# A change to a kernel

A Trainium2 kernel in raw Bass. Each change is traced through the code before it is run; then its result is given, and at the end why.

## The inputs

From the reference program:

~~~python
D_MODEL = 2048
BATCH = 1
SEQ = 256
DEPTH = 1
N_META = 16
EPS = 1e-6
HG_HEADS = 8
HG_KDIM = 128
HG_VDIM = 128
HG_WIDTH_K = HG_HEADS * HG_KDIM
HG_WIDTH_V = HG_HEADS * HG_VDIM
HG_CHUNK = 64
AT_HEADS = 8
AT_HDIM = 128
AT_WIDTH = AT_HEADS * AT_HDIM
IDX_HEADS = 16
IDX_HDIM = 64
IDX_TOPK_MAX = 256
Q_BLOCK = 128
D_FF = 5632
CONV_W = 3
IN_SIZES = (HG_WIDTH_K, HG_WIDTH_K, HG_WIDTH_V, HG_WIDTH_V,
            AT_WIDTH, AT_WIDTH, AT_WIDTH,
            IDX_HEADS * IDX_HDIM, IDX_HDIM, IDX_HEADS,
            D_MODEL, D_MODEL)
D_IN = sum(IN_SIZES)
kernel_name = "hgrn2_dsa_gated_hybrid_block"
_drawn_inputs = setup_inputs
def setup_inputs(seed: int = 0) -> dict:
    key = jax.random.key(seed)
    ks = jax.random.split(key, 20)
    nrm = jax.random.normal
    f32 = jnp.float32
    def gain(k, shape):
        return 1.0 + 0.02 * nrm(k, shape, f32)
    return {
        "x": nrm(ks[0], (BATCH, SEQ, D_MODEL), f32),
        "meta_tokens": nrm(ks[1], (N_META, D_MODEL), f32),
        "attn_norm_w": gain(ks[2], (DEPTH, D_MODEL)),
        "w_in": nrm(ks[3], (DEPTH, D_MODEL, D_IN), f32) * D_MODEL ** -0.5,
        "hgrn_lb_logits": 0.5 * nrm(ks[4], (DEPTH + 1, HG_WIDTH_K), f32),
        "hgrn_norm_w": gain(ks[5], (DEPTH, HG_VDIM)),
        "idx_k_norm_w": gain(ks[6], (DEPTH, IDX_HDIM)),
        "w_branch_hgrn": nrm(ks[7], (DEPTH, HG_WIDTH_V, D_MODEL), f32) * HG_WIDTH_V ** -0.5,
        "w_branch_dsa": nrm(ks[8], (DEPTH, AT_WIDTH, D_MODEL), f32) * AT_WIDTH ** -0.5,
        "w_out": nrm(ks[9], (DEPTH, D_MODEL, D_MODEL), f32) * D_MODEL ** -0.5,
        "ffn_norm_w": gain(ks[10], (DEPTH, D_MODEL)),
        "w_ffn_gate": nrm(ks[11], (DEPTH, D_MODEL, D_FF), f32) * D_MODEL ** -0.5,
        "w_ffn_up": nrm(ks[12], (DEPTH, D_MODEL, D_FF), f32) * D_MODEL ** -0.5,
        "ffn_conv_w": nrm(ks[13], (DEPTH, CONV_W, D_FF), f32) * CONV_W ** -0.5,
        "ffn_conv_b": 0.01 * nrm(ks[14], (DEPTH, D_FF), f32),
        "w_ffn_down": nrm(ks[15], (DEPTH, D_FF, D_MODEL), f32) * D_FF ** -0.5,
        "final_norm_w": gain(ks[16], (D_MODEL,)),
    }
def setup_inputs(seed=0):
    import zlib
    import numpy as np
    out = dict(_drawn_inputs(seed))
    spreads = {}
    factors = {'attn_norm_w': 2.87,
     'hgrn_lb_logits': 2.773,
     'hgrn_norm_w': 6.902,
     'idx_k_norm_w': 3.861,
     'ffn_norm_w': 3.937,
     'ffn_conv_b': 28.5,
     'final_norm_w': 8.42}
    for name, (base, spread) in spreads.items():
        noise = np.random.default_rng([zlib.crc32(name.encode()), seed]).standard_normal(out[name].shape)
        drawn = base * np.exp(spread * noise) if base else spread * noise
        out[name] = __import__('jax').numpy.asarray(drawn.astype(out[name].dtype))
    for name, factor in factors.items():
        out[name] = (out[name] * factor).astype(out[name].dtype)
    return out
~~~

## The kernel

This version passes the check below. Parts that the changes do not touch are left out, as marked.

~~~python
from contextlib import ExitStack
import concourse.bass as bass
from concourse import mybir
F32 = mybir.dt.float32
F32R = mybir.dt.float32r
ACT = mybir.ActivationFunctionType
ALU = mybir.AluOpType
AX = mybir.AxisListType
ds = bass.ds
P = 128
D = 2048
KT = D // P
META, SEQ = 16, 256
T = META + SEQ
T0 = META - 2
TQ = T - T0
HEADS = 8
FF = 5632
FT = FF // P
FH = FT // 2
CH = 16
IDXH = 16
TOPK = 64
EPS = 1e-6
SCALE = float(P) ** -0.5
BIG = 2.0 ** 100
FUTURE = -2.0 ** 126
TAKEN = -2.0 ** 127
KEYS = 64 + IDXH
EARLY = 7
U_KI = 0
U_IQ = U_KI + 2
U_QFI = U_IQ + 8
U_GATE = U_QFI + 24
U_ATT = U_GATE + 32
U_G = U_ATT + 24
U_MERGE = U_G + 8
U_OUT = U_MERGE + 16
U_FF = U_OUT + 16
U_DOWN = U_FF + 2 * FH
U_FF2 = U_DOWN + FH
U_DOWN2 = U_FF2 + 2 * FH
U_END = U_DOWN2 + FH
C_HQ, C_HG, C_AQ, C_IQ, C_IK, C_IW, C_GA, C_GB = 0, 3072, 4096, 7168, 8192, 8256, 8272, 10320
V_ATTN, V_FFN, V_LB0, V_LB1, V_HGN, V_IDXK, V_CB = 0, 16, 32, 40, 48, 49, 50
V_A = 94
V_C0, V_C1, V_B = 0, 44, 88
V_C2, V_C = 0, 44
LEVELS = 8
TURN_AT = (21, 22, 23, 24, 25, 27, 28, 29)
OUTPUT_AT = (22, 23, 24, 25, 27, 28, 29, 30)
END = META + P
ZB = HEADS * T * 4
class Steps:
    def __init__(self, sem):
        self.sem, self.base, self.per, self.i, self.j = sem, 0, 0, None, 0
    def enter(self, i, per):
        self.base, self.i, self.per, self.j = self.base + self.j, i, per, 0
    def leave(self, times):
        assert self.j == self.per, (self.j, self.per)
        self.base, self.i, self.j = self.base + self.per * times, None, 0
    def value(self):
        return self.base + self.j if self.i is None else self.i * self.per + (self.base + self.j)
    def link(self, eng, ins):
        ins.then_inc(self.sem, 1)
        self.j += 1
        eng.wait_ge(self.sem, self.value())
def hybrid_block(nc, x, meta_tokens, attn_norm_w, w_in, hgrn_lb_logits, hgrn_norm_w, idx_k_norm_w,
# ... lines 69 to 71 left out
    with ctx:
        SLAB = 212832
        ctx.enter_context(nc.sbuf_tensor("slab", [P, SLAB // 4], F32))
        ORIGIN = 16512
        def at(name, offset, shape, dt=F32):
            size = 4
            for n in shape[1:]:
                size *= n
            assert offset + size <= SLAB, (name, offset + size)
            return nc.alloc_sbuf_tensor_at(name, shape, dt, offset=ORIGIN + offset, align_bytes=8)
# ... lines 82 to 87 left out
        UA = 98304
# ... lines 89 to 92 left out
        R = [133120 + ZB * j for j in range(9)]
        m_hi = at("m_hi", R[0], [P, KT, TQ], F32R)
        m_lo = at("m_lo", R[0] + 16512, [P, KT, TQ], F32R)
        BIAS = R[8] + 64
        STG = R[8] + 2304
        CON = STG + 4112
# ... lines 99 to 106 left out
        z_q, z_k = z_qf[:, 0:HEADS, :], z_qf[:, HEADS:2 * HEADS, :]
# ... lines 108 to 119 left out
        ki = at("ki", R[7] + 6592, [P, T])
        xs = [at(f"xs{a}", R[5 + a], [P, 2, HEADS, P]) for a in range(2)]
        xq_all = at("xq_all", R[5], [P, HEADS, SEQ])
        k_meta = at("k_meta", R[5] + 8192, [P, HEADS, CH])
# ... lines 124 to 148 left out
        HRES = R[0] + 2 * FH * SEQ * 4
# ... lines 150 to 178 left out
        rstat = at("rstat", CON + 2304, [P, 8])
        iw_tok = at("iw_tok", CON + 2336, [P, 2, IDXH])
        pairs_meta = at("pairs_meta", CON + 2464, [P, HEADS, 2, CH])
        ps = [ctx.enter_context(nc.psum_tensor(f"ps{i}", [P, 512], F32)) for i in range(8)]
        gate_spill = nc.dram_tensor("gate_spill", (P, 2 * KT, TQ), F32).ap()
        h_spill = nc.dram_tensor("h_spill", (SEQ, D), F32).ap()
        def sem(name):
            return ctx.enter_context(nc.semaphore(name))
# ... lines 187 to 206 left out
        key_lo = sem("key_lo")
        meta_turned = sem("meta_turned")
        meta_weighted = sem("meta_weighted")
        meta_rounded = sem("meta_rounded")
        x_sum = sem("x_sum")
        x_rstd = sem("x_rstd")
        x_std = sem("x_std")
        x_diag = sem("x_diag")
        x_spread = sem("x_spread")
        x_rs_ready = sem("x_rs_ready")
        x_turned = sem("x_turned")
        uh_ready = sem("uh_ready")
        ul_ready = sem("ul_ready")
        norm_turned = sem("norm_turned")
        norm_ready = sem("norm_ready")
        vec_turned = sem("vec_turned")
        vec_ready = sem("vec_ready")
        lb_diff = sem("lb_diff")
        lb_exp = sem("lb_exp")
        key_sq = sem("key_sq")
        key_sum = sem("key_sum")
        key_std = sem("key_std")
        key_ready = sem("key_ready")
        iw_ready = sem("iw_ready")
        iq_staged = sem("iq_staged")
        scored = sem("scored")
        relu_done = sem("relu_done")
        score_added = sem("score_added")
        score_masked = sem("score_masked")
        chosen = sem("chosen")
        bias_ready = sem("bias_ready")
        sig_ready = sem("sig_ready")
        forget_ready = sem("forget_ready")
        log_ready = sem("log_ready")
        masks_made = sem("masks_made")
        intra_zeroed = sem("intra_zeroed")
        span_ready = sem("span_ready")
        decay_ready = sem("decay_ready")
        x_made = sem("x_made")
        summed = sem("summed")
        gram_done = sem("gram_done")
        gram_taken = sem("gram_taken")
        top_taken = sem("top_taken")
        diag_done = sem("diag_done")
        diag_taken = sem("diag_taken")
        meta_span = sem("meta_span")
        meta_decay = sem("meta_decay")
        meta_made = sem("meta_made")
        all_decay = sem("all_decay")
        xq_ready = sem("xq_ready")
        meta_done = sem("meta_done")
        pm_done = sem("pm_done")
        meta_taken = sem("meta_taken")
        vm_done = sem("vm_done")
        hv_turned = sem("hv_turned")
        hv_copied = sem("hv_copied")
        o_made = sem("o_made")
        o_out = sem("o_out")
        spilled = [sem("spilled0"), sem("spilled1")]
        qkv_staged = sem("qkv_staged")
        v_turned = sem("v_turned")
        logits = sem("logits")
        v_copied = sem("v_copied")
        max_ready = sem("max_ready")
        exp_done = sem("exp_done")
        p_ready = sem("p_ready")
        p_turned = sem("p_turned")
        p_copied = sem("p_copied")
        pv_done = sem("pv_done")
        ya_hi_ready = sem("ya_hi_ready")
        ya_ready = sem("ya_ready")
        o_sq_ready = sem("o_sq_ready")
        o_sum = sem("o_sum")
# ... lines 280 to 333 left out
        N_PANELS = U_END // 2
        split = (U_DOWN // 2 + FH // 4, U_DOWN2 // 2 + FH // 4)
        loads = [2 if U_MERGE <= 2 * p < U_OUT or p in split else 1 for p in range(N_PANELS)]
        landed_by = [16 * sum(loads[p % 2:p + 1:2]) for p in range(N_PANELS)]
        def x_bank(k):
            return ps[(k % EARLY + 4) % 7]
        def x_part(n):
            if n <= EARLY:
                return n - 1, x_bank(n - 1)[:, 0:P], slice(META, END)
            if n <= 2 * EARLY:
                return n - EARLY - 1, x_bank(n - EARLY - 1)[:, 2 * P:3 * P], slice(END, T)
            return n - EARLY - 1, x_bank(n - EARLY - 1)[:, 0:2 * P], slice(META, T)
        def down_at(j, i):
            q = 4 * (j // 2) + i
            return q // FH, q % FH
        def down_bank(half, chunk, u, t):
            return 4 * ((chunk + half + 1) % 2) + 2 * t + u
        def chunk_cols(c, t, u):
            return h_tok[c][:, t, :].rearrange("p (g u c) -> p u g c", u=2, c=P)[:, u, :, :]
        @block.sync
        def _(sp):
            def vector(tile, row, src, n, done):
                sp.dma_start(vec_rows[row:row + n, tile, :], src.rearrange("a (r c) -> (a r) c", c=P)).then_inc(done, 16)
# ... lines 357 to 364 left out
            def load(p, slot, source):
                sp.wait_ge(lo_ready, 2 * p - 2)
                sp.dma_start(raw[slot][:], source).then_inc(landed[slot], 16)
            def columns(first, count, source, c0):
                with sp.Fori(0, count // 2) as i:
                    for b in range(2):
                        load(2 * i + (first + b), (first + b) % 2, source[:, :, ds(512 * i + (c0 + 256 * b), 256)])
# ... lines 372 to 423 left out
        def _(pool):
# ... lines 425 to 442 left out
            with pool.Fori(1, 4) as i:
                for j in range(2):
                    pool.wait_ge(scored, 4 * i + (2 * j - 2))
                    pool.tensor_copy(iq_st[j][:], iq[:, ds(2 * i + j, 1), 2:TQ].rearrange("p a t -> p (a t)"))\
                        .then_inc(iq_staged, 1)
            pool.wait_ge(score_added, IDXH + 2)
            for t in range(2):
                w = END + P * t
# ... lines 451 to 459 left out
            def keep_where(tile, pattern, base, cm, last=False):
                ins = pool.affine_select(out=tile, in_=tile, compare_op=ALU.is_ge, fill=0.0, base=base,
                                         pattern=pattern, channel_multiplier=cm)
                if last:
                    ins.then_inc(masks_made, 1)
                else:
                    steps.link(pool, ins)
# ... lines 467 to 483 left out
            def stage_head(h):
                for n, t0 in enumerate((T0, 0, 0)):
                    pool.tensor_copy(qkv_st[:, n, t0:T], z_att[:, ds(h + 8 * n, 1), t0:T].rearrange("p a t -> p (a t)"))\
                        .then_inc(qkv_staged, 1)
# ... lines 488 to 497 left out
            def gate_pair(n, slot):
                pool.dma_start(gates[slot][:], gate_spill[:, :, :].rearrange("p (g k) t -> p g k t", g=2)
                               [:, :, n, :]).then_inc(gate_in[slot], 16)
            def scale_gates(slot, count):
                pool.wait_ge(gate_in[slot], count)
                pool.tensor_tensor(gates[slot][:], gates[slot][:],
                                   x_rs[:, T0:T].rearrange("p (a t) -> p a t", a=1).to_broadcast([P, 2, TQ]), ALU.mult)\
                    .then_inc(gate_scaled, 1)
# ... lines 506 to 517 left out
            def x_quad(q):
                for a in range(4):
                    for k in range(4):
                        pool.dma_start(x_sh[q % 2][32 * a:32 * a + 32, k, :].rearrange("j (b i) -> j b i", i=32),
                                       x_blocks[a, :, 4 * q + k, :, :]).then_inc(x_sh_in[q % 2], 16)
            def squares(n, tile, last=False):
                pool.wait_ge(out_free, n + 3)
                src = h_res[:, tile, :].rearrange("p a t -> p (a t)")
                ins = pool.tensor_tensor(h_sq[:], src, src, ALU.mult)
                if last:
                    ins.then_inc(ssq_ready, 1)
                else:
                    steps.link(pool, ins)
                    steps.link(pool, pool.tensor_tensor(ssq[:], ssq[:], h_sq[:], ALU.add))
# ... lines 532 to 558 left out
        def _(pe):
            mm = nc.tensor.matmul
            def products(acc, s, ks, mov_hi, mov_lo, wk=None, first=0, last=KT - 1):
                for k in ks:
                    mm(acc, w_hi[s][:, k, :], mov_hi(k), start=(k == first), stop=False)
                    mm(acc, w_hi[s][:, k, :], mov_lo(k), start=False, stop=False)
                    ins = mm(acc, w_lo[s][:, k, :], mov_hi(k), start=False, stop=(k == last))
                return ins
            def tokens(t0, hi=u_hi, lo=u_lo, end=T):
                return lambda k: hi[:, k, t0:end], lambda k: lo[:, k, t0:end]
            def project(n, s, bank, t0, parts=((0, KT),), between=()):
                pe.wait_ge(lo_ready, n + 1)
                for q, (a, b) in enumerate(parts):
                    ins = products(ps[bank][:, 0:T - t0], s, range(a, b), *tokens(t0))
                    if q == len(parts) - 1:
                        ins.then_inc(projected, 1)
                    if q < len(between):
                        between[q]()
            def warm_up(n):
                for _ in range(n):
                    mm(ps[7][:, 0:P], ones[:], ones[:], start=True, stop=True)
            pe.wait_ge(consts, 4)
            warm_up(3)
# ... lines 582 to 584 left out
            def turn(out, t, k):
                return nc.tensor.transpose(out, x_tok[t][:, P * k:P * k + P], ident[:])
            pe.wait_ge(meta_zeroed, 1)
            pe.wait_ge(x_in[0], 16)
# ... lines 589 to 604 left out
            def turn_rest(k):
                pe.wait_ge(ul_ready, k + 1)
                if k >= 2 * EARLY:
                    turn(x_bank(k)[:, 0:P], 1, k)
                turn(x_bank(k)[:, P:2 * P], 2, k).then_inc(x_turned, 1)
            keys_acc = ps[7][0:KEYS, 0:T]
            def keys_high(k):
                pe.wait_ge(ul_ready, k + EARLY + 1)
                mm(keys_acc, w_hi[0][:, k, 0:KEYS], u_hi[:, k, :], start=(k == 0), stop=False)
                mm(keys_acc, w_hi[0][:, k, 0:KEYS], u_lo[:, k, :], start=False, stop=False)
            def keys_low(k):
                return mm(keys_acc, w_lo[0][:, k, 0:KEYS], u_hi[:, k, :], start=False, stop=(k == KT - 1))
            for k in range(EARLY, EARLY + 4):
                turn_rest(k)
# ... lines 619 to 636 left out
            def turn_vectors():
                pe.wait_ge(vec_in, 16 * 10)
                for n, rows in enumerate((V_A, V_B, V_C)):
                    ins = nc.tensor.transpose(ps[4 + n][:, 0:rows], vec_rows[0:rows, n, :], ident[0:rows, 0:rows])
                ins.then_inc(vec_turned, 1)
            def spread_roots():
                pe.wait_ge(x_diag, 3)
                mm(ps[2][:, 0:T], ones[:], diag[:, P - META:3 * P], start=True, stop=True).then_inc(x_spread, 1)
            def key_squares():
                pe.wait_ge(key_sq, 1)
                pe.wait_ge(vec_ready, 3)
                mm(ps[2][:, 0:T], ones[0:64, :], k_sq[0:64, :], start=True, stop=True)
                mm(ps[3][64:P, 0:T], ident[0:64, 0:64], k_raw[0:64, :], start=True, stop=True)
                for t in range(2):
                    ins = nc.tensor.transpose(ps[6][:, IDXH * t:IDXH * t + IDXH],
                                              k_raw[64:KEYS, META + P * t:META + P * t + P], ident[64:KEYS, 64:KEYS])
                ins.then_inc(key_sum, 1)
# ... lines 654 to 658 left out
            for k in range(8):
                mm(ps[0][:, 0:TQ], w_lo[2][:, k, :], u_hi[:, k, T0:T], start=False, stop=False)
            pe.wait_ge(lo_ready, 3)
            products(ps[0][:, 0:TQ], 2, range(8, KT), *tokens(T0)).then_inc(projected, 1)
            project(3, 3, 1, T0, ((0, 3), (3, 10), (10, KT)), (spread_roots, turn_vectors))
            pe.wait_ge(z_free, 5)
            project(4, 0, 0, T0, ((0, 8), (8, KT)), (key_squares,))
            for n in range(5, 10):
                pe.wait_ge(z_free, n + 1)
                project(n, n % 4, n % 2, T0)
            pe.wait_ge(key_ready, 2)
            def query_forget(i, t0):
                for u in range(4):
                    if u % 2 == 0:
                        pe.wait_ge(iq_staged, 2 * i + (u // 2 + 1))
                        pe.wait_ge(relu_done, 8 * i + (2 * u + 4))
                        for t in range(2):
                            for b in range(2):
                                half = slice(64 * b, 64 * b + 64)
                                ins = mm(ps[2 + 2 * b + t][:, 0:END + P * t], iq_st[u // 2][half, P * t:P * t + P],
                                         ki[half, 0:END + P * t],
                                         start=True, stop=True)
                                if t == 1:
                                    ins.then_inc(scored, 1)
                    n = U_QFI + u
                    pe.wait_ge(z_free, 4 * i + (n + 1))
                    project(4 * i + n, n % 4, n % 2, t0)
            with pe.Fori(0, 2) as i:
                query_forget(i, T0)
            with pe.Fori(2, 4) as i:
                query_forget(i, 0)
            with pe.Fori(0, 2) as i:
                for u in range(4):
                    n = U_QFI + 16 + u
                    pe.wait_ge(z_free, 4 * i + (n + 1))
                    project(4 * i + n, n % 4, n % 2, 0)
            def grams(level):
                pe.wait_ge(x_made, 3 * level + 3)
                if level >= 2:
                    pe.wait_ge(gram_taken, 2 * level - 2)
                for h in range(HEADS):
                    ins = mm(ps[2 + 2 * (level % 2) + h // 4][:, P * (h % 4):P * (h % 4) + P],
                             xs[level % 2][:, 0, h, :], xs[level % 2][:, 1, h, :], start=True, stop=True)
                ins.then_inc(gram_done, 1)
            def diagonal(g):
                pe.wait_ge(diag_taken, 2 * g)
                for a in range(2):
                    for j in range(4):
                        cols = slice(META + P * a, META + P * a + P)
                        ins = mm(ps[6 + a][:, P * j:P * j + P], z_k[:, 4 * g + j, cols], z_q[:, 4 * g + j, cols],
                                 start=True, stop=True)
                ins.then_inc(diag_done, 1)
            def meta_pairs():
                pe.wait_ge(meta_made, 2)
                pe.wait_ge(diag_taken, 4)
                for h in range(HEADS):
                    for t in range(2):
                        ins = mm(ps[6][32 * (h % 4):32 * (h % 4) + CH, 2 * (h // 4) + t:2 * (h // 4) + t + 1],
                                 pairs_meta[:, h, t, :], ones[:, 0:1], start=True, stop=True)
                ins.then_inc(pm_done, 1)
            def meta_grams():
                pe.wait_ge(xq_ready, 1)
                pe.wait_ge(gram_taken, 14)
                pe.wait_ge(top_taken, 2)
                for h in range(HEADS):
                    ins = mm(ps[2 + h // 4][32 * (h % 4):32 * (h % 4) + CH, 0:SEQ], k_meta[:, h, :], xq_all[:, h, :],
                             start=True, stop=True)
                ins.then_inc(meta_done, 1)
            def meta_values():
                pe.wait_ge(diag_taken, 4)
                for h in range(HEADS):
                    ins = mm(ps[7][32 * (h % 4):32 * (h % 4) + CH, P * (h // 4):P * (h // 4) + P], z_v[:, h, 0:META],
                             ident[:], start=True, stop=True)
                ins.then_inc(vm_done, 1)
            def turn_v(h):
                pe.wait_ge(*((hv_copied, h - 1) if h >= 2 else (meta_taken, 4)))
                bank = ps[6 + h % 2]
                for a in range(2):
                    ins = nc.tensor.transpose(bank[:, P * a:P * a + P], z_v[:, h, META + P * a:META + P * a + P], ident[:])
                ins.then_inc(hv_turned, 1)
            def meta_outputs(g):
                pe.wait_ge(meta_taken, 4)
                if g:
                    pe.wait_ge(o_out, 4)
                for j in range(4):
                    rows = slice(32 * j, 32 * j + CH)
                    mm(ps[2 + j][:, 0:TQ], v_meta[rows, g, :], intra_meta[rows, g, :], start=True, stop=False,
                       skip_group_check=True)
            def outputs(h):
                pe.wait_ge(hv_copied, h + 1)
                o, part = ps[2 + h % 4], intra[h // 4]
                mm(o[:, 2:TQ], v_tok[h % 2][:, 0, :], part[:, h % 4, 0::2, :], start=False, stop=False,
                   skip_group_check=True)
                mm(o[:, 2 + P:TQ], v_tok[h % 2][:, 1, :], part[:, h % 4, 1, :], start=False, stop=True,
                   skip_group_check=True).then_inc(o_made, 1)
            def gate_jobs(u):
                jobs = []
                if u < 16 and u % 2:
                    jobs.append((10, lambda: grams(u // 2)))
                if u in (16, 18):
                    jobs.append((4, lambda: diagonal((u - 16) // 2)))
                if u == 18:
                    jobs.append((10, meta_grams))
# ... lines 762 to 764 left out
                if u in TURN_AT:
                    jobs.append((2, lambda: turn_v(TURN_AT.index(u))))
                if u == 22:
                    jobs.append((6, lambda: meta_outputs(0)))
                if u in OUTPUT_AT:
                    jobs.append((10, lambda: outputs(OUTPUT_AT.index(u))))
                if u == 26:
                    jobs.append((12, lambda: meta_outputs(1)))
                return jobs
            def with_jobs(n, t0, jobs):
                cuts = [0] + [k for k, _ in jobs] + [KT]
                project(n, n % 4, n % 2, t0, tuple(zip(cuts, cuts[1:])), [job for _, job in jobs])
# ... lines 777 to 781 left out
            def o_squares(h):
                pe.wait_ge(o_sq_ready, h + 1)
                if h >= 2:
                    pe.wait_ge(o_std, h - 1)
                mm(ps[2 + h % 2][:, 0:TQ], ones[:], o_sq[:, h, :], start=True, stop=True).then_inc(o_sum, 1)
            def head_logits(h):
                pe.wait_ge(qkv_staged, 3 * (h + 1))
                for m, (a, b) in enumerate(((0, P), (P, 2 * P), (2 * P, T))):
                    ins = nc.tensor.transpose(ps[6][0:b - a, P * m:P * m + P], qkv_st[:, 2, a:b], ident[:])
                ins.then_inc(v_turned, 1)
                for t in range(2):
                    mm(ps[4 + t][:, 0:END + P * t], qkv_st[:, 0, META + P * t:META + P * t + P],
                       qkv_st[:, 1, 0:END + P * t], start=True, stop=True)
                mm(ps[4][0:2, T:T + CH], qkv_st[:, 0, T0:META], qkv_st[:, 1, 0:CH],
                   start=True, stop=True).then_inc(logits, 1)
            def attention_jobs(u):
                if u == 23:
                    return [(6, lambda: head_logits(0))]
                return [(8, lambda: o_squares(u // 3))] if u % 3 == 1 else []
            for u in range(24):
                n = U_ATT + u
                if u < 2:
                    pe.wait_ge(gates_free, 32 + u + 1)
                pe.wait_ge(z_free, n - 32 + 1)
                with_jobs(n, T0 if u < 8 else 0, attention_jobs(u))
            for i in range(2):
                for u in range(4):
                    def turn_p(i=i, u=u):
                        pe.wait_ge(p_ready, 4 * i + (u + 1))
                        pe.wait_ge(v_copied, 8 * i + 2 * (u + 1))
                        for t in range(2):
                            nc.tensor.transpose(ps[6][:, P * t:P * t + P], probs[:, t, 0:P], ident[:])
                        nc.tensor.transpose(ps[6][:, 2 * P:3 * P], probs[:, 1, P:2 * P], ident[:])
                        nc.tensor.transpose(ps[6][0:CH, 3 * P:4 * P], probs[:, 0, P:END], ident[:])
                        nc.tensor.transpose(ps[7][0:CH, 0:P], probs[:, 1, 2 * P:T], ident[:])
                        nc.tensor.transpose(ps[7][0:CH, P:P + 2], probs2[:], ident[0:2, 0:2]).then_inc(p_turned, 1)
                    def values(i=i, u=u):
                        pe.wait_ge(o_std, HEADS)
                        pe.wait_ge(p_copied, 8 * i + 2 * (u + 1))
                        pe.wait_ge(ya_ready, 4 * i + (u + 1))
                        mm(ps[2][:, 0:TQ], v_keys[:, 0, :], p_first, start=True, stop=False, skip_group_check=True)
                        mm(ps[2][:, TQ - END:TQ], v_keys[:, 1, :], p_next, start=False, stop=False,
                           skip_group_check=True)
                        mm(ps[2][:, TQ - CH:TQ], v_keys[:, 2, :], p_last, start=False, stop=True,
                           skip_group_check=True).then_inc(pv_done, 1)
                    n = U_G + u
                    pe.wait_ge(z_free, 4 * i + (n - 32 + 1))
# ... lines 829 to 831 left out
            def attention_part(n, u):
                products(ps[2 * (u % 2)][:, 0:TQ], n % 4, range(8, 15), lambda k: ya_hi[:, k - 8, :],
                         lambda k: ya_lo[:, k - 8, :], first=8)
                if n == U_MERGE:
                    pe.wait_ge(ya_ready, 9)
                products(ps[2 * (u % 2)][:, 0:TQ], n % 4, (15,), lambda k: ya_hi[:, k - 8, :],
                         lambda k: ya_lo[:, k - 8, :], first=8)
            def hgrn_part(n, u):
                for k in range(8):
                    if n == U_MERGE:
                        pe.wait_ge(yh_ready, k + 1)
                    ins = products(ps[2 * (u % 2) + 1][:, 0:TQ], n % 4, (k,), lambda k: yh_hi[:, k, :],
                                   lambda k: yh_lo[:, k, :], last=7)
                ins.then_inc(projected, 1)
# ... lines 846 to 878 left out
            for half, (u_ff, u_down) in enumerate(((U_FF, U_DOWN), (U_FF2, U_DOWN2))):
                def gate_up(u, ks, half=half, u_ff=u_ff):
                    t0, cols = (0, TQ) if u < 2 else (2, SEQ)
                    ins = products(ps[4 * half + u][:, 0:cols], (u_ff + u) % 4, ks, *tokens(t0, u2_hi, u2_lo, TQ))
                    if ks[-1] == KT - 1:
                        ins.then_inc(projected, 1)
                if half == 0:
# ... lines 886 to 890 left out
                    pe.wait_ge(ssq_ready, 2)
                    mm(ps[4][:, 0:TQ], ones[:], h_sq[:], start=False, stop=True).then_inc(ssq_sum, 1)
                    gate_up(0, range(8, 15))
                    pe.wait_ge(u2l_ready, 16)
# ... lines 895 to 905 left out
                def down(j, t, half=half, u_down=u_down):
                    s = (u_down + j) % 4
                    for i in range(4):
                        c, f = down_at(j, i)
                        acc = ps[down_bank(half, c, j % 2, t)][:]
                        rows = slice(P * t, P * t + P)
                        mm(acc, hid_hi[:, f, rows], down_hi[s][:, i, :], start=(f == 0), stop=False,
                           skip_group_check=True)
                        mm(acc, hid_lo[:, f, rows], down_hi[s][:, i, :], start=False, stop=False, skip_group_check=True)
                        ins = mm(acc, hid_hi[:, f, rows], down_lo[s][:, i, :], start=False, stop=(f == FH - 1),
                                 skip_group_check=True)
                    return ins
# ... lines 918 to 920 left out
                for j in range(tail):
                    pe.wait_ge(lo_ready, u_down + j + 1)
                    if j <= FH // 2:
                        c, f = down_at(j, 3)
                        pe.wait_ge(hidl_ready, FH * half + (f + 1 if c == 0 else FH))
                    if down_at(j, 3)[0] == 1 and down_at(j, 0)[0] == 0:
                        pe.wait_ge(ff_taken, 2 * FH * (half + 1) + 4)
# ... lines 928 to 937 left out
        def _(act):
            activation = nc.scalar.activation
            def settle():
                act.wait_ge(consts, 4)
            def round_unit(n, m, landed_at):
                if m > 3:
                    act.wait_ge(projected, n - 3)
                if m % 2 == 0:
                    act.wait_ge(landed[(m // 2) % 2], landed_at)
                activation(w_hi[m % 4][:], raw[(m // 2) % 2][:, :, P * (m % 2):P * (m % 2) + P], ACT.Copy)\
                    .then_inc(hi_ready, 1)
            def ahead(n):
                if n + 3 < U_END:
                    round_unit(n + 3, n + 3, landed_by[(n + 3) // 2])
            def pace(n0, per, times):
                out = []
                for u in range(per):
                    units = [n0 + 3 + u + per * t for t in range(times)]
                    if units[-1] >= U_END:
                        return None
                    at = [landed_by[m // 2] for m in units]
                    grows = {b - a for a, b in zip(at, at[1:])}
                    if len(grows) > 1:
                        return None
                    out.append(grows.pop())
                return out
# ... lines 964 to 977 left out
            activation(spare[:, 0:1], eps[:], ACT.Sqrt).then_inc(gates_free, 2)
            activation(spare[:, 1:2], eps[:], ACT.Copy).then_inc(relu_done, 4)
            act.wait_ge(z_free, 2)
            act.wait_ge(meta_zeroed, 1)
# ... lines 982 to 984 left out
            def round_x(n):
                k, part, toks = x_part(n)
                act.wait_ge(x_turned, n)
                activation(u_hi[:, k, toks], part, ACT.Copy, scale=vec_a[:, V_ATTN + k:V_ATTN + k + 1])\
                    .then_inc(uh_ready, 1)
            def round_keys(half):
                activation(w_hi[0][:, half, 0:KEYS], raw[0][:, half, 0:KEYS], ACT.Copy)\
                    .then_inc(*((key_hi, 1) if half.start == 0 else (hi_ready, 2)))
            for n in range(1, EARLY + 1):
                round_x(n)
# ... lines 995 to 1022 left out
            def score_unit(i, u, split):
                act.wait_ge(scored, 4 * i + (u + 1))
                act.wait_ge(score_added, 4 * i + (u + 1))
                for t in range(2):
                    w = END + P * t
                    activation(relu[u % 2][t][:, 0:w], ps[2 + 2 * (u % 2) + t][:, 0:w], ACT.Relu).then_inc(relu_done, 1)
                split()
            loop(U_QFI, 4, 4, score_unit)
            for u in range(8):
                n = U_QFI + 16 + u
                ahead(n)
                if u == 1:
                    act.wait_ge(z_free, U_QFI + 16 + 2)
                    activation(sig[:], z_k[:], ACT.Sigmoid).then_inc(sig_ready, 1)
                    activation(k_sig[:], z_k[:], ACT.Sigmoid, scale=-1.0).then_inc(sig_ready, 1)
                if u == 2:
                    activation(z_q[:, :, T0:T], z_q[:, :, T0:T], ACT.Silu).then_inc(sig_ready, 1)
                if u == 5:
                    act.wait_ge(sig_ready, 3)
# ... lines 1042 to 1044 left out
            def level_decays(level):
                m, x = 1 << level, xs[level % 2]
                act.wait_ge(span_ready, 2 * level + 2)
                activation(x[:, 0, :, :], x[:, 0, :, :], ACT.Exp).then_inc(decay_ready, 1)
                if level < 7:
                    act.wait_ge(summed, level)
                    src = logs[:, :, META:T].rearrange("p h (n two m) -> p h n two m", two=2, m=m)[:, :, :, 1, :]
                    dst = x[:, 1, :, :].rearrange("p h (n m) -> p h n m", m=m)
                else:
                    act.wait_ge(summed, level)
                    src, dst = logs[:, :, END:T], x[:, 1, :, :]
                activation(dst, src, ACT.Exp).then_inc(decay_ready, 1)
            def copy_v(h):
                act.wait_ge(hv_turned, h + 1)
                if h >= 2:
                    act.wait_ge(o_made, h - 1)
                activation(v_tok[h % 2][:], ps[6 + h % 2][:, 0:2 * P].rearrange("p (a b) -> p a b", a=2),
                           ACT.Copy).then_inc(hv_copied, 1)
            def take_o(h):
                act.wait_ge(o_made, h + 1)
                activation(z_v[:, h, T0:T], ps[2 + h % 4][:, 0:TQ], ACT.Copy).then_inc(o_out, 1)
# ... lines 1066 to 1145 left out
            def gate_sigmoid(n):
                act.wait_ge(gate_scaled, n + 1)
                activation(gates[n % 4][:], gates[n % 4][:], ACT.Sigmoid).then_inc(gate_sig, 1)
# ... lines 1149 to 1158 left out
            def store_turned(u):
                act.wait_ge(h_turned, u + 1)
                for a in range(4):
                    act.dma_start(h_blocks[a, :, u, :, :],
                                  h_sh[u % 4][32 * a:32 * a + 32, :].rearrange("j (b i) -> j b i", i=32))\
                        .then_inc(h_out[u % 4], 16)
# ... lines 1165 to 1174 left out
            def squares(c, u, ts=(0, 1)):
                for t in ts:
                    n = 8 + (2 * u + t if c == 0 else 4 + 2 * t + u) + 1
                    act.wait_ge(down_added, n)
                    if n > 10:
                        act.wait_ge(f_sq_ready, n - 10)
                    activation(f_scr[n % 2][:].rearrange("p (g c) -> p g c", c=P), chunk_cols(c, t, u), ACT.Square,
                               accum_out=f_acc[:, t, 2 * c + u:2 * c + u + 1]).then_inc(f_sq_ready, 1)
            for half, (u_ff, u_down) in enumerate(((U_FF, U_DOWN), (U_FF2, U_DOWN2))):
                def ff_unit(i, u, split, half=half):
                    split()
                    if u < 2:
                        act.wait_ge(ff_taken, 4 * i + (2 * FH * half + u + 5))
                        activation(conv[u][:], conv[u][:], ACT.Silu).then_inc(silu_ready, 1)
                    else:
                        a = u - 2
                        act.wait_ge(ff_taken, 4 * i + (2 * FH * half + u + 5))
                        settle()
                        activation(hid_hi[:, ds(2 * i + a, 1), :].rearrange("p a t -> p (a t)"), conv[a][:], ACT.Copy)\
                            .then_inc(hidh_ready, 1)
# ... lines 1195 to 1213 left out
        def _(dve):
# ... lines 1215 to 1217 left out
            def rest(n, m):
                dve.wait_ge(hi_ready, n + 1)
                v.tensor_tensor(w_lo[m % 4][:], raw[(m // 2) % 2][:, :, P * (m % 2):P * (m % 2) + P],
                                w_hi[m % 4][:].bitcast(F32), ALU.subtract).then_inc(lo_ready, 1)
            def ahead(n, m):
                if isinstance(n, int) and n + 3 >= U_END:
                    return
                rest(n + 3, m + 3)
# ... lines 1226 to 1239 left out
            def rest_x(n):
                k, part, toks = x_part(n)
                dve.wait_ge(uh_ready, n)
                v.scalar_tensor_tensor(u_lo[:, k, toks], part, vec_a[:, V_ATTN + k:V_ATTN + k + 1],
                                       u_hi[:, k, toks].bitcast(F32), ALU.mult, ALU.subtract).then_inc(ul_ready, 1)
# ... lines 1245 to 1274 left out
            def take_iq(n):
                dve.wait_ge(projected, n + 1)
                v.tensor_tensor(iq[:, n - U_IQ, :], ps[n % 2][:, 0:TQ], x_rs[:, T0:T], ALU.mult).then_inc(z_free, 1)
# ... lines 1278 to 1294 left out
            dve.wait_ge(key_std, 1)
            v.tensor_scalar(iw_tok[:].rearrange("p a b -> p (a b)"), ps[6][:, 0:2 * IDXH],
                            (IDXH ** -0.5) * (64 ** -0.5), None, ALU.mult).then_inc(key_ready, 1)
            link(v.reciprocal(k_rs[:], k_rs[:]))
            v.scalar_tensor_tensor(ki[0:64, :], k_raw[0:64, :], vec_a[0:64, V_IDXK:V_IDXK + 1], k_rs[0:64, :],
# ... lines 1300 to 1309 left out
            def add_score(i, t0):
                for u in range(4):
                    m = U_QFI + u
                    dve.wait_ge(relu_done, 8 * i + (2 * u + 2 + 4))
                    dve.wait_ge(score_added, 4 * i + (u + 2))
                    for t in range(2):
                        w = END + P * t
                        ins = v.scalar_tensor_tensor(score[t][:, 0:w], relu[u % 2][t][:, 0:w],
                                                     iw_tok[:, t, ds(4 * i + u, 1)], score[t][:, 0:w], ALU.mult, ALU.add)
                    ins.then_inc(score_added, 1)
                    ahead(4 * i + m, m)
                    dve.wait_ge(projected, 4 * i + (m + 1))
                    v.tensor_tensor(z_qf[:, ds(4 * i + u, 1), t0:T].rearrange("p a t -> p (a t)"),
                                    ps[m % 2][:, 0:T - t0], x_rs[:, t0:T], ALU.mult).then_inc(z_free, 1)
            with dve.Fori(0, 2) as i:
                add_score(i, T0)
            with dve.Fori(2, 4) as i:
                add_score(i, 0)
            def top_keys(t, rounds):
                row = score[t][:, 0:END + P * t]
                for r in range(rounds):
                    link(v.max(top8[:], row))
                    link(v.match_replace(row, top8[:], row, TAKEN))
            for u in range(8):
                m = U_QFI + 16 + u
                if u == 0:
                    dve.wait_ge(score_masked, 2)
                if u < 4:
                    top_keys(u // 2, 4)
                    if u % 2:
                        t = u // 2
                        w = END + P * t
                        link(v.tensor_scalar(bias[:, t, 0:w], score[t][:, 0:w], TAKEN, BIG, ALU.is_equal, ALU.mult))
                        v.tensor_scalar(bias[:, t, 0:w], bias[:, t, 0:w], -BIG, None, ALU.add).then_inc(chosen, 1)
                if u in (4, 5):
                    dve.wait_ge(sig_ready, 2)
                    for h in range(4 * u - 16, 4 * u - 12):
                        v.tensor_scalar(z_k[:, h, 0:END], k_sig[:, h, 0:END], lb[:, 3, h:h + 1], None, ALU.mult)
                        v.tensor_scalar(z_k[:, h, T - 1:END - 1:-1], k_sig[:, h, END:T], lb[:, 3, h:h + 1], None,
                                        ALU.mult).then_inc(forget_ready, 1)
                ahead(m, m)
                dve.wait_ge(projected, m + 1)
                v.tensor_tensor(z_v[:, u, 0:END], ps[m % 2][:, 0:END], x_rs[:, 0:END], ALU.mult)
                v.tensor_tensor(z_v[:, u, T - 1:END - 1:-1], ps[m % 2][:, END:T], x_rs[:, END:T], ALU.mult)\
                    .then_inc(z_free, 1)
            def halves(tile, m):
                return tile.rearrange("p h (n two m) -> p h n two m", two=2, m=m)
            def spans(level):
                m, x = 1 << level, xs[level % 2]
                if level >= 2:
                    dve.wait_ge(gram_done, level - 1)
                dve.wait_ge(summed, level)
                if level < 7:
                    for a, out in ((0, x[:, 0, :, :]), (1, x[:, 0, :, ::-1])):
                        c = halves(logs[:, :, META + P * a:META + P * a + P], m)
                        v.tensor_tensor(halves(out, m)[:, :, :, 0, :],
                                        c[:, :, :, 0, m - 1:m].to_broadcast([P, HEADS, 64 // m, m]), c[:, :, :, 0, :],
                                        ALU.subtract).then_inc(span_ready, 1)
                else:
                    v.tensor_tensor(x[:, 0, :, :], logs[:, :, END - 1:END].to_broadcast([P, HEADS, P]),
                                    logs[:, :, META:END], ALU.subtract).then_inc(span_ready, 2)
            def weigh(level):
                m, x = 1 << level, xs[level % 2]
                dve.wait_ge(decay_ready, 2 * level + 2)
                if level < 7:
                    for a in range(2):
                        xk = halves(x[:, 0, :, :], m)[:, :, :, a, :]
                        v.tensor_tensor(xk, xk, halves(z_k[:, :, META + P * a:META + P * a + P], m)[:, :, :, a, :],
                                        ALU.mult).then_inc(x_made, 1)
                    xq = x[:, 1, :, :].rearrange("p h (n m) -> p h n m", m=m)
                    v.tensor_tensor(xq, xq, halves(z_q[:, :, META:T], m)[:, :, :, 1, :], ALU.mult).then_inc(x_made, 1)
                else:
                    v.tensor_tensor(x[:, 0, :, :], x[:, 0, :, :], z_k[:, :, META:END], ALU.mult).then_inc(x_made, 2)
                    v.tensor_tensor(x[:, 1, :, :], x[:, 1, :, :], z_q[:, :, END:T], ALU.mult).then_inc(x_made, 1)
            def sum_up(level):
                m = 1 << level
                c = halves(logs[:] if level < 4 else logs[:, :, META:T], m)
                n = (T if level < 4 else SEQ) // (2 * m)
                v.tensor_tensor(c[:, :, :, 1, :], c[:, :, :, 1, :],
                                c[:, :, :, 0, m - 1:m].to_broadcast([P, HEADS, n, m]), ALU.add).then_inc(summed, 1)
            def take_level(level):
                m = 1 << level
                dve.wait_ge(gram_done, level + 1)
                if level == 0:
                    dve.wait_ge(masks_made, 8)
                for g in range(2):
                    dve.wait_ge(gram_taken, 2 * level - 1 + g) if level else dve.wait_ge(intra_zeroed, 2)
                    v.copy_predicated(halves(intra[g][:, :, 0:2, :].rearrange("p h a t -> p h (a t)"), m)[:, :, :, 1, :],
                                      masks[:, level:level + 1, :].bitcast(mybir.dt.int32)
                                      .rearrange("p a (n m) -> p a n m", m=m).to_broadcast([P, 4, P // m, m]),
                                      ps[2 + 2 * (level % 2) + g][:].rearrange("p (h n m) -> p h n m", h=4, m=m))\
                        .then_inc(gram_taken, 1)
            def take_diagonal(g):
                dve.wait_ge(diag_done, g + 1)
                dve.wait_ge(gram_taken, 14)
                for a, mask in ((0, ident), (1, anti)):
                    v.copy_predicated(intra[g][:, :, a, :],
                                      mask[:].bitcast(mybir.dt.int32).rearrange("p (a t) -> p a t", a=1)
                                      .to_broadcast([P, 4, P]),
                                      ps[6 + a][:].rearrange("p (h t) -> p h t", h=4)).then_inc(diag_taken, 1)
            dve.wait_ge(sig_ready, 3)
            dve.wait_ge(log_ready, HEADS)
            for u in range(32):
# ... lines 1413 to 1424 left out
                if u == 11:
                    dve.wait_ge(meta_decay, 3)
                    v.tensor_tensor(k_meta[:], k_meta[:], z_k[:, :, 0:META], ALU.mult).then_inc(meta_made, 1)
                    for t in range(2):
                        w = CH - 1 + t
                        p = pairs_meta[:, :, t, 0:w]
                        link(v.tensor_tensor(p, p, z_k[:, :, 0:w], ALU.mult))
                        link(v.tensor_tensor(p, p, z_q[:, :, w - 1:w].to_broadcast([P, HEADS, w]), ALU.mult))
                    v.tensor_copy(spare[:, 4:5], spare[:, 3:4]).then_inc(meta_made, 1)
                ahead(m, m)
# ... lines 1435 to 1439 left out
                if u == 16:
                    dve.wait_ge(all_decay, 1)
                    v.tensor_tensor(xq_all[:], xq_all[:], z_q[:, :, META:T], ALU.mult).then_inc(xq_ready, 1)
                if u in (17, 19):
                    take_diagonal((u - 17) // 2)
            def mask_logits(h):
                dve.wait_ge(logits, h + 1)
                for t in range(2):
                    w = END + P * t
                    v.scalar_tensor_tensor(probs[:, t, 0:w], ps[4 + t][:, 0:w], SCALE, bias[:, t, 0:w],
                                           ALU.mult, ALU.add)
                link(v.scalar_tensor_tensor(probs2[:], ps[4][0:2, T:T + CH], SCALE, bias2[:], ALU.mult, ALU.add))
                for t in range(2):
                    v.tensor_reduce(stat[:, t:t + 1], probs[:, t, 0:END + P * t], AX.X, ALU.max)
                link(v.tensor_reduce(stat[0:2, 2:3], probs2[:], AX.X, ALU.max))
                v.tensor_scalar(stat[:, 0:3], stat[:, 0:3], -1.0, None, ALU.mult).then_inc(max_ready, 1)
            dve.wait_ge(o_made, HEADS)
            for u in range(24):
                m, h = U_ATT + u, u // 3
                ahead(m, m)
                t0 = T0 if u < 8 else 0
                if u == 23:
                    dve.wait_ge(bias_ready, 2)
# ... lines 1463 to 1541 left out
                    def low(a):
                        dve.wait_ge(hidh_ready, 2 * i + (FH * half + a + 1))
                        j = ds(2 * i + a, 1)
                        v.tensor_tensor(hid_lo[:, j, :].rearrange("p a t -> p (a t)"), conv[a][:],
                                        hid_hi[:, j, :].rearrange("p a t -> p (a t)").bitcast(F32), ALU.subtract)\
                            .then_inc(hidl_ready, 1)
# ... lines 1548 to 1576 left out
                def add(c, u, t, half=half):
                    h = chunk_cols(c, t, u)
                    bank = ps[down_bank(half, c, u, t)][:].rearrange("p (g c) -> p g c", c=P)
                    v.tensor_tensor(h, bank, h, ALU.add).then_inc(down_added, 1)
# ... lines 1581 to 1610 left out
_INS = ['x', 'meta_tokens', 'attn_norm_w', 'w_in', 'hgrn_lb_logits', 'hgrn_norm_w', 'idx_k_norm_w',
        'w_branch_hgrn', 'w_branch_dsa', 'w_out', 'ffn_norm_w', 'w_ffn_gate', 'w_ffn_up',
        'ffn_conv_w', 'ffn_conv_b', 'w_ffn_down', 'final_norm_w']
def kernel(**inputs):
# ... lines 1615 to 1619 left out
    for name in _INS:
        a = np.ascontiguousarray(inputs[name])
        arrays[f"in_{name}_dram"] = a
        args.append(nc.dram_tensor(f"in_{name}_dram", a.shape, mybir.dt.from_np(a.dtype), kind="ExternalInput").ap())
    args.append(nc.dram_tensor("out_0_dram", (1, SEQ, D), F32, kind="ExternalOutput").ap())
# ... lines 1625 to 1628 left out
~~~

## The check

Each version is built for the chip and then run in the instruction-level simulator with its race detector on. The run must end, and the outputs must be finite and agree with the reference within bounds. A version can fail by a data race, a semaphore race, a deadlock, NaN or inf, wrong values, a read of memory that it has not written, or a refusal by the build. The simulator fills memory that was never written with NaN and refuses most reads of bytes that still belong to an earlier tile.

## Change 1, to the kernel above

~~~diff
--- before.py
+++ after.py
@@ -240,6 +240,7 @@
         log_ready = sem("log_ready")
         masks_made = sem("masks_made")
         intra_zeroed = sem("intra_zeroed")
+        banks_cleared = sem("banks_cleared")
         span_ready = sem("span_ready")
         decay_ready = sem("decay_ready")
         x_made = sem("x_made")
@@ -692,21 +693,37 @@
                     n = U_QFI + 16 + u
                     pe.wait_ge(z_free, 4 * i + (n + 1))
                     project(4 * i + n, n % 4, n % 2, 0)
+            def seen_by(level):
+                if level == 7:
+                    return [(slice(0, P), lambda t: t)]
+                if level == 6:
+                    return [(slice(64 * j, 64 * j + 64), lambda t, j=j: t[:, 64 * j:64 * j + 64]) for j in range(2)]
+                if level == 5:
+                    return [(slice(32 * j, 32 * j + 32), lambda t, q=q: t[:, 32 * q:32 * q + 32])
+                            for j, q in enumerate((0, 3, 1, 2))]
+                return [(slice(32 * j, 32 * j + 32),
+                         lambda t, j=j: t.rearrange("p (b c) -> p b c", c=16)[:, j:8 - j:7 - 2 * j, :]) for j in range(4)]
             def grams(level):
                 pe.wait_ge(x_made, 3 * level + 3)
+                if level == 0:
+                    pe.wait_ge(banks_cleared, 6)
                 if level >= 2:
                     pe.wait_ge(gram_taken, 2 * level - 2)
                 for h in range(HEADS):
-                    ins = mm(ps[2 + 2 * (level % 2) + h // 4][:, P * (h % 4):P * (h % 4) + P],
-                             xs[level % 2][:, 0, h, :], xs[level % 2][:, 1, h, :], start=True, stop=True)
+                    out = ps[2 + 2 * (level % 2) + h // 4][:, P * (h % 4):P * (h % 4) + P]
+                    for rows, cols in seen_by(level):
+                        ins = mm(cols(out[rows, :]), xs[level % 2][:, 0, h, rows], cols(xs[level % 2][:, 1, h, :]),
+                                 start=True, stop=True)
                 ins.then_inc(gram_done, 1)
             def diagonal(g):
                 pe.wait_ge(diag_taken, 2 * g)
                 for a in range(2):
                     for j in range(4):
-                        cols = slice(META + P * a, META + P * a + P)
-                        ins = mm(ps[6 + a][:, P * j:P * j + P], z_k[:, 4 * g + j, cols], z_q[:, 4 * g + j, cols],
-                                 start=True, stop=True)
+                        for i in range(4):
+                            q = 3 - i if a else i
+                            keys, queries = (slice(META + P * a + 32 * b, META + P * a + 32 * b + 32) for b in (i, q))
+                            ins = mm(ps[6 + a][32 * i:32 * i + 32, P * j + 32 * q:P * j + 32 * q + 32],
+                                     z_k[:, 4 * g + j, keys], z_q[:, 4 * g + j, queries], start=True, stop=True)
                 ins.then_inc(diag_done, 1)
             def meta_pairs():
                 pe.wait_ge(meta_made, 2)
@@ -1347,6 +1364,10 @@
                         v.tensor_scalar(z_k[:, h, 0:END], k_sig[:, h, 0:END], lb[:, 3, h:h + 1], None, ALU.mult)
                         v.tensor_scalar(z_k[:, h, T - 1:END - 1:-1], k_sig[:, h, END:T], lb[:, 3, h:h + 1], None,
                                         ALU.mult).then_inc(forget_ready, 1)
+                if u in (6, 7):
+                    dve.wait_ge(relu_done, 2 * IDXH + 4)
+                    for b in range(3):
+                        v.memset(ps[3 * u - 16 + b][:], 0.0).then_inc(banks_cleared, 1)
                 ahead(m, m)
                 dve.wait_ge(projected, m + 1)
                 v.tensor_tensor(z_v[:, u, 0:END], ps[m % 2][:, 0:END], x_rs[:, 0:END], ALU.mult)
~~~

### Trace

1. The diff, hunk by hunk.
 - A semaphore `banks_cleared` is added.
 - `seen_by(level)` returns row slices and column selectors.
 - `grams` waits for `banks_cleared` 6 at level 0 and writes blocks of banks 2..5 instead of whole 128x128 tiles.
 - `diagonal` writes 32x32 blocks of banks 6 and 7.
 - DVE, in its loop over `u` for the value units, waits `relu_done` 36 at `u` 6 and 7 and clears three banks each time.

2. Which banks does DVE clear? `ps[3 * u - 16 + b]` with u = 6 gives 2, 3, 4; u = 7 gives 5, 6, 7. That makes six increments of 1, and `grams` waits for 6. Banks 0 and 1, used by `project`, are not touched. A memset of F32 in PSUM by VectorE is legal: the Trainium skill's page on PSUM lets VectorE write 4-byte dtypes.

3. Can the memset meet a bank still in use? Banks 2..5 last held the scores. ACT reads them in `score_unit`, two `relu_done` increments per unit, 16 units, after an initial `then_inc(relu_done, 4)`: 32 + 4 = 36 = `2 * IDXH + 4`. The last trip of `add_score`, i = 3 and u = 3, already waited for 24 + 6 + 2 + 4 = 36. So every Relu has read its bank, and each Relu followed `scored` from PE. For bank 6, DVE reads the transposes itself for `iw_tok`, and the wait in its next `link` covers that read; ACT's `round_x` reads are followed by DVE's `uh_ready` waits. Bank 7 held `keys_acc`, whose result feeds `key_squares`, `ki` and then the scores; the reader is in omitted lines, but `ki` is needed before any score, and all scores are done. During the value units, U_QFI+16 to U_QFI+23, PE writes only `ps[n % 2]`. No open access remains.

4. Can the new waits deadlock? DVE's wait for 36 is already met when it is reached. PE reaches `grams(0)` in gate unit u = 1, after the value units; DVE's clears precede its own takes of value units 6 and 7, which need only projections already ahead of `grams`. The wait for 6 is met on every schedule. The semaphore has one incrementer and one waiter, so no other increment can meet that wait.

5. Is PE ordered against the clear of banks 6 and 7? `diagonal(0)` comes at u = 16, later in PE's queue than `grams(0)`, whose wait covers all six. DVE's later reads of cleared words follow `gram_done` or `diag_done`, which PE raises after that wait. This orders the same-engine read after the memset as well, through a semaphore, which matters because the Trainium skill's VectorE page warns that program order alone does not.

6. Do the kept blocks contain every pair that the masks can pick? In `spans` and `weigh`, key slot p is token p of tile 0 in even halves, and token 127 − p of tile 1 in odd halves. Queries are packed: columns 0..63 from tile 0, 64..127 from tile 1, each column run of m belonging to one block of 2m tokens.
 - Level 6, m = 64: tile 0 keys 0..63 with columns 0..63; tile 1 keys 64..127 with columns 64..127. `seen_by(6)` gives exactly these.
 - Level 5, m = 32: tile 0 block 0 is rows 0..31, columns 0..31; block 1 is rows 64..95, columns 32..63. Tile 1 block 0 is rows 96..127, columns 64..95; block 1 is rows 32..63, columns 96..127. The row groups j = 0, 1, 2, 3 thus need q = 0, 3, 1, 2, as coded.
 - Levels 0..4, 2m at most 32: rows 32j..32j+31 are tile 0 tokens whose queries occupy 16-column chunk j, and tile 1 tokens 96−32j..127−32j, whose queries begin at column 64 + 48 − 16j, chunk 7 − j. The slice `j:8 - j:7 - 2 * j` gives 0,7; 1,6; 2,5; 3,4.
 - Level 7 keeps the full product.

7. Do output and moving operand agree in shape? `cols` is applied to both: [32, 2, 16] against [128, 2, 16] at low levels. The stationary slice `[:, 0, h, rows]` has 32, 64 or 128 columns, matching the output partitions. Each matmul stays inside one 2 KiB bank, starts at partition 0, 32, 64 or 96, and contracts over 128 rows, so only column tiles differ. The Trainium skill's TensorE page gives the output's start partition as the column tile, at 32j. The lambdas bind `j` and `q` by default argument, so late binding does not spoil them.

8. Does `start=True` many times per bank destroy earlier blocks? It clears bits over the bank and quadrant, not data, and each block is complete in one matmul. Neighbouring blocks are never accumulated onto, so the cleared bits have no effect. The later `meta_outputs` opens each of its banks with `start=True` over all of `0:TQ`.

9. Does `take_level` read unwritten words? It reads whole banks. At levels 0 and 1 the words outside the blocks are zeros from the memset. At level 2 and on they are zeros or finite products of older levels, and `copy_predicated` moves only masked positions. The masks are built in partly omitted lines; with the old full products they had to pick only true pairs, which step 6 covers. Reuse remains guarded by `gram_taken, 2 * level - 2`: level 2 waits 2, level 6 waits 10.

10. Are the diagonal blocks right? For a = 0, `ident` picks p = t, blocks (i, i). For a = 1, `z_k` is stored reversed, `anti` picks p = 127 − t, so row block i meets query block 3 − i, as `q = 3 - i if a else i` says. The output columns `P * j + 32 * q` end at 512, the end of the bank, and the slices end at META + 256 = 272 = T. For g = 1 the same blocks are rewritten after `diag_taken` 2, and stale words are zeros.

11. Space: no SBUF is added. One semaphore joins a list whose full length is partly omitted.

12. Weighing: no fault found. The riskiest new access is the predicated read of bank words that no matmul writes. It is closed by `v.memset(ps[3 * u - 16 + b][:], 0.0).then_inc(banks_cleared, 1)` with `pe.wait_ge(banks_cleared, 6)`. The forecast is a pass; the remaining doubt is the omitted reader of bank 7 and the omitted mask code.

Verdict before the run: it passes the check (chance of passing: 88 in 100).

### Result

The version passed the check. It also gave the right result on a Trainium2 chip.

## Why change 1 passed

A near version read memory that it had not written, or went out of bounds:

~~~text
RuntimeError: Attempt to read data for psum tensor ps4 (id: 5) accessed memory that's partially uninitialized
~~~

From that version to this one:

~~~diff
--- before.py
+++ after.py
@@ -241,4 +241,5 @@
         masks_made = sem("masks_made")
         intra_zeroed = sem("intra_zeroed")
+        banks_cleared = sem("banks_cleared")
         span_ready = sem("span_ready")
         decay_ready = sem("decay_ready")
@@ -705,4 +706,6 @@
             def grams(level):
                 pe.wait_ge(x_made, 3 * level + 3)
+                if level == 0:
+                    pe.wait_ge(banks_cleared, 6)
                 if level >= 2:
                     pe.wait_ge(gram_taken, 2 * level - 2)
@@ -1362,4 +1365,8 @@
                         v.tensor_scalar(z_k[:, h, T - 1:END - 1:-1], k_sig[:, h, END:T], lb[:, 3, h:h + 1], None,
                                         ALU.mult).then_inc(forget_ready, 1)
+                if u in (6, 7):
+                    dve.wait_ge(relu_done, 2 * IDXH + 4)
+                    for b in range(3):
+                        v.memset(ps[3 * u - 16 + b][:], 0.0).then_inc(banks_cleared, 1)
                 ahead(m, m)
                 dve.wait_ge(projected, m + 1)
~~~

The weakest place is `take_level`, which reads a whole bank through `ps[2 + 2 * (level % 2) + g][:]`, while the new `grams` writes only blocks below level 7. At levels 0 to 4 each 32-row group gets column chunks `j` and `7 - j`: 32 of a head's 128 columns.

The near version lacks only the semaphore, the two waits and the memset, and stops on `ps4`, "partially uninitialized". The message does not name the instruction. The likely reader is `take_level(1)` at `g = 0`, since level 1 uses banks 4 and 5. For head 3, columns 384 to 511, no printed earlier write to `ps4` goes past column 383, so 96 columns per row group stay unwritten. The old full 128x128 product filled them. Why `ps2` raised nothing at level 0 the printed lines do not settle.

Here `v.memset(ps[3 * u - 16 + b][:], 0.0)` fills banks 2 to 7, and `pe.wait_ge(banks_cleared, 6)` puts the blocks after all six clears. `dve.wait_ge(relu_done, 2 * IDXH + 4)`, 36, puts the clears after the last Relu read. `seen_by` keeps every masked pair.

The deciding rule comes from the message and the stated check: every word that `copy_predicated` reads as data must have been written, whether or not the mask selects it.

The trace in hindsight. The forecast was right. Step 9 decided it: it names the whole-bank read and the zeros outside the blocks, and step 12 names the memset and wait that close it. The near version's message confirms that risk. Recounts agree: banks 2 to 4 and 5 to 7, 36 for `relu_done`, row groups to `q` = 0, 3, 1, 2, chunk pairs 0,7 to 3,4, and an end at 272. Steps 3 and 9 rested on left-out lines, the reader of bank 7 and the building of the masks, and step 11 on a partly printed semaphore list. The pass with the right result on the chip settles those doubts for this version.

To carry over. When matmuls are narrowed to the blocks a mask can select, check whether the masked read still spans the whole PSUM bank, and which earlier write, ordered before the blocks, fills the rest.
